# A change to a kernel

A Trainium2 kernel in raw Bass. Each change is traced through the code before it is run; then its result is given, and at the end why.

## The inputs

From the reference program:

~~~python
D_MODEL = 1024
BATCH = 1
SEQ = 128
DEPTH = 1
DEC_BATCH = 1
DEC_SEQ = 512
PAST_LEN = 128
GRID_W = 64
N_FOUR_GROUPS = 4
FOUR_GROUP = 128
FOUR_W = N_FOUR_GROUPS * FOUR_GROUP
N_HEADS = 4
HEAD_K = 128
HEAD_V = 128
HGRN_K_W = N_HEADS * HEAD_K
HGRN_V_W = N_HEADS * HEAD_V
D_FF = 2816
CHUNK = 32
N_MOD = 9
EPS = 1e-6
IN_COLS = FOUR_W + 3 * HGRN_K_W + 2 * HGRN_V_W + 2 * D_MODEL
kernel_name = "hybrid_fnet_hgrn2_macaron_diffusion_step"
_drawn_inputs = setup_inputs
def setup_inputs(seed: int = 0) -> dict:
    key = jax.random.key(seed)
    ks = jax.random.split(key, 17)
    n = jax.random.normal
    f32 = jnp.float32
    return {
        "x_prompt": n(ks[0], (BATCH, SEQ, D_MODEL), f32),
        "x_sample": n(ks[1], (DEC_BATCH, DEC_SEQ, D_MODEL), f32),
        "state_hgrn": 0.5 * n(ks[2], (DEC_BATCH, DEPTH, 2, N_HEADS, HEAD_K, HEAD_V), f32),
        "c": n(ks[3], (DEC_BATCH, D_MODEL), f32),
        "c_ctx": n(ks[4], (D_MODEL,), f32),
        "w_mod": 0.5 * D_MODEL ** -0.5 * n(ks[5], (DEPTH, D_MODEL, N_MOD * D_MODEL), f32),
        "b_mod": 0.01 * n(ks[6], (DEPTH, N_MOD * D_MODEL), f32),
        "norm_pre": 1.0 + 0.05 * n(ks[7], (DEPTH, 3, D_MODEL), f32),
        "norm_post": 1.0 + 0.05 * n(ks[8], (DEPTH, 3, D_MODEL), f32),
        "ffn_w_in": D_MODEL ** -0.5 * n(ks[9], (DEPTH, 2, D_MODEL, 2 * D_FF), f32),
        "ffn_w_out": D_FF ** -0.5 * n(ks[10], (DEPTH, 2, D_FF, D_MODEL), f32),
        "w_in": D_MODEL ** -0.5 * n(ks[11], (DEPTH, D_MODEL, IN_COLS), f32),
        "w_four": FOUR_W ** -0.5 * n(ks[12], (DEPTH, FOUR_W, D_MODEL), f32),
        "hgrn_gain": 1.0 + 0.05 * n(ks[13], (DEPTH, HGRN_V_W), f32),
        "w_hgrn": HGRN_V_W ** -0.5 * n(ks[14], (DEPTH, HGRN_V_W, D_MODEL), f32),
        "w_out": D_MODEL ** -0.5 * n(ks[15], (DEPTH, D_MODEL, D_MODEL), f32),
        "lb_logits": 0.5 * n(ks[16], (DEPTH + 1, 2, HGRN_K_W), f32),
    }
def setup_inputs(seed=0):
    import zlib
    import numpy as np
    out = dict(_drawn_inputs(seed))
    spreads = {}
    factors = {'state_hgrn': 8.0, 'norm_post': 3.451, 'hgrn_gain': 6.248}
    for name, (base, spread) in spreads.items():
        noise = np.random.default_rng([zlib.crc32(name.encode()), seed]).standard_normal(out[name].shape)
        drawn = base * np.exp(spread * noise) if base else spread * noise
        out[name] = __import__('jax').numpy.asarray(drawn.astype(out[name].dtype))
    for name, factor in factors.items():
        out[name] = (out[name] * factor).astype(out[name].dtype)
    return out
~~~

## The kernel

This version passes the check below. Parts that the changes do not touch are left out, as marked.

~~~python
import concourse.bass as bass
from concourse import mybir
P = 128
D = 1024
KT = D // P
CTX, LAT = 128, 512
T = CTX + LAT
HALF = T // 2
NCH = T // P
DFF = 2816
FT = DFF // P
NH = 4
NMOD = 9
EPS = 1e-6
# ... lines 15 to 19 left out
ACT = mybir.ActivationFunctionType
ALU = mybir.AluOpType
# ... lines 22 to 28 stand in the diff
    ("ffn1_out", KT // 2, [1] * 6),
]
# ... lines 31 to 36 stand in the diff
    def __init__(self, slabs, dmas, bodies, kinds):
        self.base, self.raw0, self.bodies, self.kinds = slabs, list(dmas), bodies, kinds
        self.per = len(kinds)
        self.raw_per = [16 * sum(k for n, k in enumerate(kinds) if n % 2 == s) for s in (0, 1)]
# ... lines 41 to 48 stand in the diff
def plan():
    out, slabs, dmas = {}, 0, [0, 0]
    for name, bodies, kinds in PHASES:
        ph = Phase(slabs, dmas, bodies, kinds)
# ... lines 53 to 56 left out
def hybrid_step_kernel(nc, x_prompt, x_sample, state_hgrn, c, c_ctx, w_mod, b_mod, norm_pre, norm_post,
                       ffn_w_in, ffn_w_out, w_in, w_four, hgrn_gain, w_hgrn, w_out, lb_logits,
                       t_const, t_dft, t_mask, y_prompt, y_sample, new_state):
    PLAN, NSLAB = plan()
    top = [(nc.sbuf_base + 31) // 32 * 32]
    def place(name, shape, dtype, at=None):
        size = mybir.dt.size(dtype)
        for n in shape[1:]:
            size *= n
        if at is None:
            at = top[0]
            top[0] = (at + size + 31) // 32 * 32
        return nc.alloc_sbuf_tensor_at(name, shape, dtype, offset=at)
# ... lines 70 to 78 left out
    Whi = [place(f"Whi{s}", [P, KT, P], fp32r) for s in (0, 1)]
    Wlo = [place(f"Wlo{s}", [P, KT, P], fp32r) for s in (0, 1)]
    TT = [place(f"TT{s}", [P, T], fp32) for s in (0, 1, 2)]
    ident = place("ident", [P, P + 2], fp32)
    ones_d = place("ones_d", [P, P], fp32)
    ones_h = place("ones_h", [P, P], fp32)
    VA = place("VA", [P, 120], fp32)
    VB = place("VB", [P, 36], fp32)
    MV = place("MV", [P, NMOD * KT, 2], fp32)
    Avec = place("Avec", [P, 3, KT, 2], fp32)
    Gvec = place("Gvec", [P, 3, KT, 2], fp32)
    LB = place("LB", [P, 6, 8], fp32)
    mask = place("mask", [P, 7, P], u8)
    S2 = place("S2", [P, KT, 32], fp32)
    assert top[0] <= nc.sbuf_usable_end, (top[0], nc.sbuf_usable_end)
    def tile_at(n):
        return mid_at + n * TB
# ... lines 96 to 103 left out
    BT = [place(f"BT{s}", [P, T], fp32, at=tile_at(n)) for s, n in enumerate((37, 38, 39, 40, 42, 43))]
    BH = BT[3:6]
    RS = place("RS", [P, T], fp32, at=tile_at(41))
# ... lines 107 to 120 stand in the diff
    Ohi = place("Ohi", [P, NH, T], fp32r, at=tile_at(8))
    Olo = place("Olo", [P, NH, T], fp32r, at=tile_at(12))
    MGhi = place("MGhi", [P, KT, T], fp32r, at=tile_at(16))
    MGlo = place("MGlo", [P, KT, T], fp32r, at=tile_at(24))
    PP = [nc.alloc_psum_tensor(f"PP{n}", [P, 2, 512], fp32) for n in range(4)]
    def halves(n):
        return PP[n][:, :, 0:HALF]
    def flat(n):
        return PP[n][:, :, :].rearrange("p a b -> p (a b)")
    def two(ap):
        return ap.rearrange("p (a b) -> p a b", a=2)
    sems = {}
    def sem(name):
        if name not in sems:
            sems[name] = nc.alloc_semaphore(name)
        return sems[name]
    raw_full = [sem("raw_full0"), sem("raw_full1")]
# ... lines 138 to 149 stand in the diff
    def _(sp):
        sp.dma_start(ident[:, :], t_const).then_inc(sem("const_in"), 16)
        sp.dma_start(rowsA[0:72, :], b_mod.rearrange("l (r q) -> (l r) q", q=P)).then_inc(sem("rows_in"), 16)
        sp.dma_start(rowsA[72:96, :], norm_pre.rearrange("l s (r q) -> (l s r) q", q=P)).then_inc(sem("rows_in"), 16)
        sp.dma_start(rowsA[96:120, :], norm_post.rearrange("l s (r q) -> (l s r) q", q=P)).then_inc(sem("rows_in"), 16)
        sp.dma_start(rowsB[0:4, :], hgrn_gain.rearrange("l (r q) -> (l r) q", q=P)).then_inc(sem("rows_in"), 16)
        sp.dma_start(rowsB[4:20, :], lb_logits.rearrange("l d (r q) -> (l d r) q", q=P)).then_inc(sem("rows_in"), 16)
        sp.dma_start(rowsB[20:28, :], c.rearrange("l (r q) -> (l r) q", q=P)).then_inc(sem("rows_in"), 16)
# ... lines 158 to 163 left out
        def load(ph, body, pos, parts, first=False):
            if not first:
                sp.wait_ge(lo_done, ph.slab(body, pos) - 1)
            for k0, kn, src in parts:
                sp.dma_start(raw[pos % 2][:, k0:k0 + kn, :], src).then_inc(raw_full[pos % 2], 16)
        def col(ap, start):
            return ap[:, :, bass.ds(start, P)]
        def ffn_in_pair(ph, w, j, first=False):
# ... lines 172 to 194 left out
        def load_ffn_out(f):
            ph = PLAN[f"ffn{f}_out"]
            w = ffn_w_out[0, f].rearrange("(k p) n -> p k n", p=P)
            with sp.Fori(0, ph.bodies) as j:
                for n2 in range(2):
                    for s, (k0, kn) in enumerate(OUT_SPLIT):
                        load(ph, j, 3 * n2 + s, [(0, kn, w[:, k0:k0 + kn, bass.ds(j * 2 * P + n2 * P, P)])])
# ... lines 202 to 208 stand in the diff
        ph = PLAN["mix_merge"]
        w4 = w_four[0].rearrange("(k p) n -> p k n", p=P)
# ... lines 211 to 217 left out
        ph = PLAN["mix_out"]
# ... lines 219 to 224 left out
        for part in range(2):
            sp.wait_ge(sem("out_tile"), 4 * (part + 1))
            cols = slice(512 * part, 512 * (part + 1))
# ... lines 228 to 232 left out
    def _(pool):
        def split_lo(first, count):
            with pool.Fori(0, count // 2) as j:
                for s in range(2):
                    pool.wait_ge(hi_done, j * 2 + (first + s + 1))
                    nc.gpsimd.tensor_tensor(Wlo[s][:, :, :], raw[s][:, :, :], Whi[s][:, :, :].bitcast(fp32),
                                            ALU.subtract).then_inc(lo_done, 1)
        def boundary(b):
            for n in range(1, KT, 2):
                pool.wait_ge(sem("y_scaled"), b * KT + n + 1)
# ... lines 243 to 249 stand in the diff
            first = until
    @block.tensor
    def _(pe):
        mm = nc.tensor.matmul
        def slab(ph, body, pos, rhs, outs, k_total=KT, first_slab=True, last_slab=True):
            pe.wait_ge(lo_done, ph.slab(body, pos) + 1)
            s = pos % 2
            count = {}
            last = None
            for k, ((hi, lo), out) in enumerate(zip(rhs, outs)):
                n = outs.count(out)
                seen = count.get(out, 0)
                count[out] = seen + 1
                for a, (w, x) in enumerate(((Whi[s], hi), (Whi[s], lo), (Wlo[s], hi))):
                    for half in range(2):
                        last = mm(PP[out][:, half, 0:HALF], w[:, k, :], x[:, half * HALF:(half + 1) * HALF],
                                  start=first_slab and seen == 0 and a == 0,
                                  stop=last_slab and seen == n - 1 and a == 2)
            last.then_inc(slab_done, 1)
        def first_slabs(ph, b):
            for s in range(2):
                pe.wait_ge(lo_done, ph.slab(0, s) + 1)
            for k in range(KT):
                pe.wait_ge(sem("h_ready"), b * KT + k + 1)
                hi, lo = h_tiles[k]
                for s in range(2):
                    for a, (w, x) in enumerate(((Whi[s], hi), (Whi[s], lo), (Wlo[s], hi))):
                        for half in range(2):
                            m = mm(PP[s][:, half, 0:HALF], w[:, k, :], x[:, half * HALF:(half + 1) * HALF],
                                   start=k == 0 and a == 0, stop=k == KT - 1 and a == 2)
                    if k == KT - 1:
                        m.then_inc(slab_done, 1)
        h_tiles = [(Hhi[:, k, :], Hlo[:, k, :]) for k in range(KT)]
        def stat(src, n, out, one, first=True, last=True):
            for half in range(2):
                m = mm(PP[out][:, half, 0:HALF], one[:, :], src[:, half * HALF:(half + 1) * HALF],
                       start=first, stop=last)
            return m
        def transpose(out, in_):
            k = in_.shape[0]
            return nc.tensor.transpose(out, in_, ident[0:k, 0:k])
# ... lines 291 to 365 left out
        def boundary(b, y0, last=False):
# ... lines 367 to 377 left out
            for n in range(KT):
                pe.wait_ge(sem("x_sq"), (b + 1) * KT + n + 1)
                stat(TT[n % 2], n, 3, ones_d, n == 0, n == KT - 1).then_inc(sem("x_stat"), 1)
# ... lines 381 to 420 stand in the diff
            pe.wait_ge(sem("v_im"), g + 1)
            if g:
# ... lines 423 to 430 stand in the diff
        ch_dft(0)
        pos_dft(2)
        ch_dft(1)
# ... lines 434 to 494 stand in the diff
            for n2 in range(2):
                pe.wait_ge(sem("ga_ready"), j * 2 + (n2 + 1))
# ... lines 497 to 502 stand in the diff
        ph = PLAN["mix_out"]
        mg = [(MGhi[:, k, :], MGlo[:, k, :]) for k in range(KT)]
        with pe.Fori(0, ph.bodies) as j:
# ... lines 506 to 513 left out
    def _(act):
        A = nc.scalar.activation
        def split_hi(ph, body, pos):
            act.wait_ge(raw_full[pos % 2], ph.raw_need(body, pos + 2))
            A(Whi[pos % 2][:, :, :], raw[pos % 2][:, :, :], ACT.Copy).then_inc(hi_done, 1)
        def slab_wait(ph, body, pos):
            act.wait_ge(slab_done, ph.slab(body, pos) + 1)
# ... lines 521 to 548 left out
        ph = PLAN["ffn0_in"]
# ... lines 550 to 552 left out
        def make_h(b):
# ... lines 554 to 558 left out
            def full(n):
# ... lines 560 to 562 left out
                for cond, t0, t1 in TOK:
                    m = A(BH[n % 3][:, t0:t1], BT[n % 3][:, t0:t1], ACT.Identity,
                          bias=MV[:, 3 * b * KT + n, cond:cond + 1], scale=Avec[:, b, n, cond:cond + 1])
# ... lines 566 to 620 left out
        def ffn_out(f, y0, last=False):
            ph = PLAN[f"ffn{f}_out"]
            bodies = ph.bodies - 1 if last else ph.bodies
# ... lines 624 to 630 left out
            if last:
                for n2 in range(2):
                    for s in range(3):
                        slab_wait(ph, bodies, 3 * n2 + s)
                        if 3 * n2 + s < 4:
                            split_hi(ph, bodies, 3 * n2 + s)
                    evac_y(bodies, n2, y0)
# ... lines 638 to 644 stand in the diff
        act.dma_start(maskf[:, :, :], t_mask).then_inc(sem("mask_in"), 16)
# ... lines 646 to 706 stand in the diff
                slab_wait(ph, j, 3 * n2)
                act.wait_ge(sem("mg_ready"), j * 2 + (n2 + 1))
                A(two(TT[0][:, :]), halves(0), ACT.Sigmoid).then_inc(sem("ga_ready"), 1)
                split_hi(ph, j, 3 * n2)
                slab_wait(ph, j, 3 * n2 + 1)
                A(two(TT[1][:, :]), halves(1), ACT.Sigmoid).then_inc(sem("gb_ready"), 1)
                split_hi(ph, j, 3 * n2 + 1)
                slab_wait(ph, j, 3 * n2 + 2)
# ... lines 715 to 718 left out
        ph = PLAN["mix_out"]
# ... lines 720 to 730 left out
    def _(dve):
        V = nc.vector
        chain = [0]
        def link(ins):
            chain[0] += 1
            ins.then_inc(sem("dve_chain"), 1)
            dve.wait_ge(sem("dve_chain"), chain[0])
# ... lines 738 to 745 left out
        V.memset(LB[:, 0, 4:5], 0.0).then_inc(sem("t_free"), 2)
# ... lines 747 to 833 left out
        def ffn_out(f, y0, last=False):
            ph = PLAN[f"ffn{f}_out"]
            link(V.memset(TT[2][:, :], 0.0))
            bodies = ph.bodies - 1 if last else ph.bodies
# ... lines 838 to 846 left out
        boundary(0)
# ... lines 848 to 888 stand in the diff
        def blocks(tensor, hd, array, h, side):
            return tensor[:, array, hd, :].rearrange("p (b c) -> p b c", c=2 * h)[:, :, side * h:(side + 1) * h]
# ... lines 891 to 947 stand in the diff
                dve.wait_ge(slab_done, ph.slab(j, 3 * n2 + 2) + 1)
                dve.wait_ge(sem("gb_ready"), j * 2 + (n2 + 2))
                V.tensor_tensor(two(TT[0][:, :]), two(TT[0][:, :]), halves(2), ALU.mult).then_inc(sem("branch_a"), 1)
                V.tensor_tensor(two(TT[1][:, :]), two(TT[1][:, :]), halves(3), ALU.mult).then_inc(sem("branch_b"), 1)
# ... lines 952 to 954 left out
                V.tensor_tensor(TT[2][:, :], TT[0][:, :], TT[1][:, :], ALU.add).then_inc(sem("mg_ready"), 1)
# ... lines 956 to 959 left out
        ph = PLAN["mix_out"]
# ... lines 961 to 965 left out
        dve.wait_ge(sem("state_out"), 32 * NH)
# ... lines 967 to 975 left out
def _tables():
# ... lines 977 to 985 left out
    row, col = t // 64, t % 64
# ... lines 987 to 990 left out
    mask = np.stack([(x >> k) == 1 for k in range(7)], axis=1)
# ... lines 992 to 1008 left out
~~~

## The check

Each version is built for the chip and then run in the instruction-level simulator with its race detector on. The run must end, and the outputs must be finite and agree with the reference within bounds. A version can fail by a data race, a semaphore race, a deadlock, NaN or inf, wrong values, a read of memory that it has not written, or a refusal by the build. The simulator fills memory that was never written with NaN and refuses most reads of bytes that still belong to an earlier tile.

## Change 1, to the kernel above

~~~diff
--- before.py
+++ after.py
@@ -22,7 +22,8 @@
 PHASES = [
     ("ffn0_in", FT, [1, 1]),
     ("ffn0_out", KT // 2, [1] * 6),
-    ("mix_in", 12, [1, 1]),
+    ("mix_heads", NH // 2, [1] * 10),
+    ("mix_u", NH // 2, [1, 1]),
     ("mix_merge", KT // 2, [1, 1, 2, 1, 1, 2]),
     ("mix_out", KT // 2, [1, 1]),
     ("ffn1_in", FT, [1, 1]),
@@ -31,6 +32,7 @@
 MOD_EARLY = 4
 MOD_LATE = NMOD * D // 512 - MOD_EARLY
 MOD_LATE_FREE = MOD_LATE
+HEAD_COLS = [512, 1024, 1536, 2048, 2560]
 KEYS = [(0, 0), (0, 1), (0, 2), (0, 3), (1, 0), (1, 2), (1, 3), (1, 4)]
 OUT_SPLIT = [(0, 8), (8, 7), (15, 7)]
 class Phase:
@@ -41,8 +43,7 @@
     def slab(self, body, pos):
         return body * self.per + (self.base + pos)
     def raw_need(self, body, pos):
-        if pos >= self.per:
-            body, pos = body + 1, pos - self.per
+        body, pos = body + pos // self.per, pos % self.per
         s = pos % 2
         within = 16 * sum(k for n, k in enumerate(self.kinds[:pos + 1]) if n % 2 == s)
         return body * self.raw_per[s] + (self.raw0[s] + within)
@@ -107,14 +108,20 @@
     OUTB = place("OUTB", [P, NCH, D], fp32, at=tile_at(0))
     Yhi = place("Yhi", [P, NH, T], fp32r, at=tile_at(0))
     Ylo = place("Ylo", [P, NH, T], fp32r, at=tile_at(4))
-    UT = place("UT", [P, NCH, 512], fp32, at=tile_at(8))
-    VRI = place("VRI", [P, 2, NH, T], fp32, at=tile_at(12))
-    DFT = place("DFT", [P, 4608], fp32, at=tile_at(20))
+    UT = [place(f"UT{g}", [P, NCH, P], fp32, at=tile_at(18 + 4 * g)) for g in range(NH)]
+    VRI = [place(f"VRI{g}", [P, 2, T], fp32, at=tile_at(n)) for g, n in enumerate((32, 34, 37, 40))]
+    DFTS = place("DFTS", [P, 512], fp32, at=tile_at(36))
+    DFTL = [[place(f"DFTL{part}{a}", [P, 512], fp32, at=tile_at(16 + 8 * part + 4 * (a // 2) + a % 2))
+             for a in range(4)] for part in range(2)]
     QD = place("QD", [P, 2, NH, T], fp32, at=tile_at(8))
     KD = place("KD", [P, 2, NH, T], fp32, at=tile_at(16))
     FD = place("FD", [P, 2, NH, T], fp32, at=tile_at(24))
     VT = place("VT", [P, NCH, 512], fp32, at=tile_at(32))
     GT = place("GT", [P, NH, T], fp32, at=tile_at(36))
+    AT = place("AT", [P, T], fp32, at=tile_at(0))
+    KX = [place(f"KX{n}", [P, T], fp32, at=tile_at(1 + n)) for n in range(2)]
+    OT = place("OT", [P, T], fp32, at=tile_at(3))
+    maskf = place("maskf", [P, 7, P], fp32, at=tile_at(4))
     KTOK = place("KTOK", [P, 8, P], fp32, at=tile_at(40))
     SV = place("SV", [P, 2, 4, P], fp32, at=tile_at(40) + 4096)
     SO = place("SO", [P, 2, P], fp32, at=tile_at(40) + 8192)
@@ -138,12 +145,12 @@
     hi_done, lo_done = sem("hi_done"), sem("lo_done")
     slab_done = sem("slab_done")
     TOK = [(0, 0, CTX), (1, CTX, T)]
-    KX = [TT[2], place("KX1", [P, T], fp32, at=tile_at(40))]
-    maskf = place("maskf", [P, 7, P], fp32, at=tile_at(40))
     def level_ap(tensor, hd, first, tokens, h):
         base = tensor[:, 0, hd, first:first + tokens]
         return bass.AP(base.tensor, base.offset,
                        [[2 * NH * T, P], [2 * h, tokens // (2 * h)], [NH * T + h, 2], [1, h]])
+    def pair_of(hd, lev):
+        return 2 + (hd + lev) % 2
     block_cm = nc.Block()
     block = block_cm.__enter__()
     @block.sync
@@ -202,7 +209,12 @@
         load_ffn_in(0)
         load_ffn_out(0)
         wi = w_in[0].rearrange("(k p) n -> p k n", p=P)
-        ph = PLAN["mix_in"]
+        ph = PLAN["mix_heads"]
+        with sp.Fori(0, ph.bodies) as hp:
+            for a in range(2):
+                for n, first_col in enumerate(HEAD_COLS):
+                    load(ph, hp, 5 * a + n, [(0, KT, col(wi, hp * 2 * P + (first_col + a * P)))])
+        ph = PLAN["mix_u"]
         with sp.Fori(0, ph.bodies) as j:
             for s in range(2):
                 load(ph, j, s, [(0, KT, col(wi, j * 2 * P + s * P))])
@@ -243,7 +255,7 @@
                 nc.gpsimd.tensor_tensor(XT[:, n, :], XT[:, n, :], BT[n % 6][:, :], ALU.add)\
                     .then_inc(sem("x_new1"), 1)
         first = 0
-        for b, name in enumerate(("mix_in", "ffn1_in", None)):
+        for b, name in enumerate(("mix_heads", "ffn1_in", None)):
             until = PLAN[name].base + 2 if name else NSLAB
             split_lo(first, until - first)
             boundary(b)
@@ -381,40 +393,112 @@
         ffn_in(0)
         ffn_out(0, 0)
         boundary(0, 0)
-        ph = PLAN["mix_in"]
-        def plain(first, bodies):
-            with pe.Fori(first, first + bodies) as j:
-                for s in range(2):
-                    pe.wait_ge(sem("t_free"), j * 2 + (s + 1))
-                    slab(ph, j, s, h_tiles, [s] * KT)
-        def transposed_slabs(j):
-            for s in range(2):
-                pe.wait_ge(sem("t_free"), j * 2 + (s + 1))
-                slab(ph, j, s, h_tiles, [s] * KT)
-        def transposes(j):
-            for s in range(2):
-                pe.wait_ge(sem("t_ready"), j * 2 + (s + 1))
-                for ch in range(NCH):
-                    m = transpose(flat(2 + s)[:, ch * P:(ch + 1) * P], TT[s][:, ch * P:(ch + 1) * P])
-                m.then_inc(sem("tok_T"), 1)
-        first_slabs(ph, 1)
-        transposes(0)
-        transposed_slabs(1)
-        transposes(1)
-        pe.wait_ge(sem("dft_in"), 16)
-        pe.wait_ge(sem("t_free"), 4 + 2)
+        heads, first = PLAN["mix_heads"], PLAN["mix_heads"].base
+        def quarter(i, part):
+            s = i % 2
+            if part == 0:
+                pe.wait_ge(lo_done, first + i + 1)
+                pe.wait_ge(sem("t_free"), i + 1)
+            for k in (2 * part, 2 * part + 1):
+                hi, lo = h_tiles[k]
+                for a, (w, x) in enumerate(((Whi[s], hi), (Whi[s], lo), (Wlo[s], hi))):
+                    for half in range(2):
+                        m = mm(PP[s][:, half, 0:HALF], w[:, k, :], x[:, half * HALF:(half + 1) * HALF],
+                               start=k == 0 and a == 0, stop=k == KT - 1 and a == 2)
+            if part == 3:
+                m.then_inc(slab_done, 1)
+        def token_major(i):
+            s = i % 2
+            pe.wait_ge(sem("t_ready"), i + 1)
+            for ch in range(NCH):
+                m = transpose(flat(s)[:, ch * P:(ch + 1) * P], TT[s][:, ch * P:(ch + 1) * P])
+            m.then_inc(sem("tok_T"), 1)
+        def diagonal(hd):
+            pe.wait_ge(sem("ks_ready"), hd + 1)
+            if hd:
+                pe.wait_ge(sem("o_std"), hd)
+            for ch in range(NCH):
+                cols = slice(ch * P, (ch + 1) * P)
+                m = mm(flat(pair_of(hd, 0))[:, cols], KX[0][:, cols], QD[:, 0, hd, cols], start=True, stop=True)
+            m.then_inc(sem("lev_mm"), 1)
+        def level(hd, lev):
+            pe.wait_ge(sem("kx_ready"), 7 * hd + lev)
+            pe.wait_ge(sem("upd_done"), 8 * hd + lev)
+            if lev == 1:
+                if hd:
+                    pe.wait_ge(sem("o_full"), hd)
+            elif lev == 2:
+                pe.wait_ge(sem("at_start"), hd + 1)
+            else:
+                pe.wait_ge(sem("at_done"), 7 * hd + lev - 2)
+            for ch in range(NCH):
+                m = mm(flat(pair_of(hd, lev))[:, ch * P:(ch + 1) * P], KX[lev % 2][:, ch * P:(ch + 1) * P],
+                       level_ap(QD, hd, ch * P, P, 1 << (lev - 1)), start=True, stop=True)
+            m.then_inc(sem("lev_mm"), 1)
+        def keys_to_tokens(hd):
+            pe.wait_ge(sem("upd_done"), 8 * hd + 8)
+            pe.wait_ge(sem("at_done"), 7 * hd + 6)
+            for e, (d, ch) in enumerate(KEYS):
+                m = transpose(flat(pair_of(hd, 0))[:, e * P:(e + 1) * P], KD[:, d, hd, ch * P:(ch + 1) * P])
+            m.then_inc(sem("kT"), 1)
+        def key_values(hd):
+            pe.wait_ge(sem("ktok"), hd + 1)
+            pe.wait_ge(sem("t_free"), 5 * hd + 4 + 2)
+            pe.wait_ge(sem("at_done"), 7 * hd + 7)
+            for e, (d, ch) in enumerate(KEYS):
+                m = mm(flat(pair_of(hd, 1))[:, e * P:(e + 1) * P], KTOK[:, e, :], VT[:, ch, hd * P:(hd + 1) * P],
+                       start=True, stop=True)
+            m.then_inc(sem("kv_mm"), 1)
+        def outputs(hd):
+            pe.wait_ge(sem("sv_done"), hd + 1)
+            for ch in range(NCH):
+                out = flat(pair_of(hd, 0))[:, ch * P:(ch + 1) * P]
+                m = mm(out, VT[:, ch, hd * P:(hd + 1) * P], AT[:, ch * P:(ch + 1) * P], start=True, stop=ch == 0)
+                if ch:
+                    mm(out, SV[:, 0, ch - 1, :], QD[:, 1, hd, ch * P:(ch + 1) * P], start=False, stop=False)
+                    m = mm(out, SV[:, 1, 4 - ch, :], QD[:, 0, hd, ch * P:(ch + 1) * P], start=False, stop=True)
+            m.then_inc(sem("o_mm"), 1)
+        def output_stat(hd):
+            pe.wait_ge(sem("o_sq"), hd + 1)
+            stat(OT, 0, pair_of(hd, 1), ones_h).then_inc(sem("o_stat"), 1)
+        first_slabs(heads, 1)
+        for h in range(NH + 1):
+            for t in range(20 if h < NH else 16):
+                if h or t >= 8:
+                    quarter(5 * h + t // 4, t % 4)
+                if h and t % 2 and t <= 11:
+                    level(h - 1, (t + 3) // 2)
+                if h and t == 12:
+                    keys_to_tokens(h - 1)
+                if h and t == 13:
+                    key_values(h - 1)
+                if h and t == 15:
+                    outputs(h - 1)
+                if h and t == 16:
+                    output_stat(h - 1)
+                if h < NH and t == 17:
+                    diagonal(h)
+                if h < NH and t == 18:
+                    token_major(5 * h + 3)
+                if h < NH and t == 19:
+                    level(h, 1)
+                if h == NH and t >= 5 and t % 4 == 1:
+                    token_major(5 * NH + (t - 5) // 4)
+        output_stat(NH - 1)
+        token_major(5 * NH + 3)
+        pe.wait_ge(sem("dft_in"), 16 * 9)
+        pe.wait_ge(sem("t_free"), 24 + 2)
+        pe.wait_ge(sem("o_full"), NH)
         def pos_dft(g):
             if g >= 2:
                 pe.wait_ge(sem("v_re"), g - 1)
                 pe.wait_ge(sem("v_im"), g - 1)
             pr, bank = 2 * (g % 2), g % 2
-            u = lambda ch: UT[:, ch, g * P:(g + 1) * P]
-            mm(PP[pr][:, 0, 0:P], u(0), DFT[:, 256:384], start=True, stop=True)
-            mm(PP[pr][:, 0, P:2 * P], u(0), DFT[:, 384:512], start=True, stop=True)
+            mm(PP[pr][:, 0, 0:P], UT[g][:, 0, :], DFTS[:, 256:384], start=True, stop=True)
+            mm(PP[pr][:, 0, P:2 * P], UT[g][:, 0, :], DFTS[:, 384:512], start=True, stop=True)
             for part, out in ((0, PP[pr][:, 1, :]), (1, PP[1][:, bank, :])):
                 for a in range(4):
-                    at = 512 + part * 2048 + a * 512
-                    m = mm(out, u(1 + a), DFT[:, at:at + 512], start=a == 0, stop=a == 3)
+                    m = mm(out, UT[g][:, 1 + a, :], DFTL[part][a][:, :], start=a == 0, stop=a == 3)
             m.then_inc(sem("v_ready"), 1)
         def ch_dft(g):
             pe.wait_ge(sem("v_re"), g + 1)
@@ -423,8 +507,8 @@
                 pe.wait_ge(sem("ylo_done"), g)
             for half in range(2):
                 cols = slice(half * HALF, (half + 1) * HALF)
-                mm(PP[3][:, half, 0:HALF], DFT[:, 0:P], VRI[:, 0, g, cols], start=True, stop=False)
-                m = mm(PP[3][:, half, 0:HALF], DFT[:, P:2 * P], VRI[:, 1, g, cols], start=False, stop=True)
+                mm(PP[3][:, half, 0:HALF], DFTS[:, 0:P], VRI[g][:, 0, cols], start=True, stop=False)
+                m = mm(PP[3][:, half, 0:HALF], DFTS[:, P:2 * P], VRI[g][:, 1, cols], start=False, stop=True)
             m.then_inc(sem("yf_ready"), 1)
         pos_dft(0)
         pos_dft(1)
@@ -434,61 +518,6 @@
         pos_dft(3)
         ch_dft(2)
         ch_dft(3)
-        plain(2, 6)
-        pe.wait_ge(sem("ylo_done"), 4)
-        with pe.Fori(8, 10) as j:
-            transposed_slabs(j)
-            transposes(j)
-        plain(10, 2)
-        pe.wait_ge(sem("t_free"), 24 + 2)
-        for hp in range(NH // 2):
-            heads = (2 * hp, 2 * hp + 1)
-            for lev in range(8):
-                for a, hd in enumerate(heads):
-                    if lev:
-                        pe.wait_ge(sem("kx_ready"), 14 * hp + 2 * (lev - 1) + a + 1)
-                    if lev == 1:
-                        pe.wait_ge(sem("at_start"), 2 * hp + a + 1)
-                    elif lev > 1:
-                        pe.wait_ge(sem("at_done"), 14 * hp + 2 * (lev - 2) + a + 1)
-                    for ch in range(NCH):
-                        out = flat(a)[:, ch * P:(ch + 1) * P]
-                        if lev == 0:
-                            q = QD[:, 0, hd, ch * P:(ch + 1) * P]
-                            mm(out, KD[:, 0, hd, ch * P:(ch + 1) * P], q, start=True, stop=False)
-                            m = mm(out, KD[:, 1, hd, ch * P:(ch + 1) * P], q, start=False, stop=True)
-                        else:
-                            h = 1 << (lev - 1)
-                            m = mm(out, KX[a][:, ch * P:(ch + 1) * P], level_ap(QD, hd, ch * P, P, h),
-                                   start=True, stop=True)
-                    m.then_inc(sem("lev_mm"), 1)
-            for a, hd in enumerate(heads):
-                pe.wait_ge(sem("upd_done"), 16 * hp + 14 + a + 1)
-                if hd:
-                    pe.wait_ge(sem("ktok"), hd)
-                for e, (d, ch) in enumerate(KEYS):
-                    m = transpose(flat(2)[:, e * P:(e + 1) * P], KD[:, d, hd, ch * P:(ch + 1) * P])
-                m.then_inc(sem("kT"), 1)
-                pe.wait_ge(sem("ktok"), hd + 1)
-                if hd:
-                    pe.wait_ge(sem("sv_done"), hd)
-                for e, (d, ch) in enumerate(KEYS):
-                    m = mm(flat(3)[:, e * P:(e + 1) * P], KTOK[:, e, :], VT[:, ch, hd * P:(hd + 1) * P],
-                           start=True, stop=True)
-                m.then_inc(sem("kv_mm"), 1)
-                pe.wait_ge(sem("sv_done"), hd + 1)
-                pe.wait_ge(sem("at_done"), 14 * hp + 12 + a + 1)
-                for ch in range(NCH):
-                    out = flat(a)[:, ch * P:(ch + 1) * P]
-                    m = mm(out, VT[:, ch, hd * P:(hd + 1) * P], TT[a][:, ch * P:(ch + 1) * P],
-                           start=True, stop=ch == 0)
-                    if ch:
-                        mm(out, SV[:, 0, ch - 1, :], QD[:, 1, hd, ch * P:(ch + 1) * P], start=False, stop=False)
-                        m = mm(out, SV[:, 1, 4 - ch, :], QD[:, 0, hd, ch * P:(ch + 1) * P], start=False, stop=True)
-                m.then_inc(sem("o_mm"), 1)
-                pe.wait_ge(sem("o_sq"), hd + 1)
-                stat(TT[2], 0, 2, ones_h).then_inc(sem("o_stat"), 1)
-                pe.wait_ge(sem("o_done"), hd + 1)
         ph = PLAN["mix_merge"]
         fh = [(Yhi[:, k, :], Ylo[:, k, :]) for k in range(NH)] + [(Ohi[:, k, :], Olo[:, k, :]) for k in range(NH)]
         with pe.Fori(0, ph.bodies) as j:
@@ -497,6 +526,8 @@
                 slab(ph, j, 3 * n2, h_tiles, [0] * KT)
                 pe.wait_ge(sem("gb_ready"), j * 2 + (n2 + 1))
                 slab(ph, j, 3 * n2 + 1, h_tiles, [1] * KT)
+                pe.wait_ge(sem("ylo_done"), NH)
+                pe.wait_ge(sem("o_done"), NH)
                 pe.wait_ge(sem("branch_b"), j * 2 + (n2 + 1))
                 slab(ph, j, 3 * n2 + 2, fh, [2] * NH + [3] * NH)
         pe.wait_ge(sem("mg_done"), KT + 1)
@@ -638,7 +669,6 @@
         make_h(0)
         ffn_in(0)
         ffn_out(0, 0)
-        act.dma_start(DFT[:, :], t_dft).then_inc(sem("dft_in"), 16)
         boundary(0)
         make_h(1)
         act.wait_ge(sem("h_ready"), 2 * KT)
@@ -646,61 +676,104 @@
         def fourier_re(g):
             act.wait_ge(sem("v_ready"), g + 1)
             pr = 2 * (g % 2)
-            A(VRI[:, :, g, 0:P], PP[pr][:, 0, 0:2 * P].rearrange("p (a b) -> p a b", a=2), ACT.Copy)
-            A(VRI[:, 0, g, P:T], PP[pr][:, 1, :], ACT.Copy).then_inc(sem("v_re"), 1)
+            A(VRI[g][:, :, 0:P], PP[pr][:, 0, 0:2 * P].rearrange("p (a b) -> p a b", a=2), ACT.Copy)
+            A(VRI[g][:, 0, P:T], PP[pr][:, 1, :], ACT.Copy).then_inc(sem("v_re"), 1)
         def fourier_hi(g):
             act.wait_ge(sem("yf_ready"), g + 1)
             A(two(Yhi[:, g, :]), halves(3), ACT.Copy).then_inc(sem("yhi_done"), 1)
-        ph = PLAN["mix_in"]
-        for i in range(24):
-            s, section = i % 2, i // NH
-            slab_wait(ph, i // 2, s)
+        heads = PLAN["mix_heads"]
+        def evac_slab(i):
+            s = i % 2
+            act.wait_ge(slab_done, heads.base + i + 1)
             act.wait_ge(sem("t_free"), i + 1)
-            func = ACT.Copy if section in (0, 4) else ACT.Sigmoid
+            func = ACT.Copy if i >= 5 * NH or i % 5 == 3 else ACT.Sigmoid
             A(two(TT[s][:, :]), halves(s), func).then_inc(sem("t_ready"), 1)
-            split_hi(ph, i // 2, s)
-            if i == 3:
-                for g in range(NH):
-                    fourier_re(g)
-                    if g >= 1:
-                        fourier_hi(g - 1)
-                fourier_hi(NH - 1)
-        for hp in range(NH // 2):
-            for a in range(2):
-                act.wait_ge(sem("lev_mm"), 16 * hp + a + 1)
-                A(TT[a][:, :], flat(a)[:, 0:T], ACT.Copy).then_inc(sem("at_start"), 1)
-            act.wait_ge(sem("mask_set"), 1)
-            for lev in range(1, 8):
-                h = 1 << (lev - 1)
-                for a in range(2):
-                    act.wait_ge(sem("upd_done"), 16 * hp + 2 * (lev - 1) + a + 1)
-                    if lev > 1:
-                        act.wait_ge(sem("lev_mm"), 16 * hp + 2 * (lev - 1) + a + 1)
-                    A(KX[a][:, :].rearrange("p (b e c) -> p b e c", e=2, c=h), level_ap(KD, 2 * hp + a, 0, T, h),
-                      ACT.Copy).then_inc(sem("kx_ready"), 1)
-            for a in range(2):
-                hd = 2 * hp + a
-                for d in range(2):
-                    act.dma_start(SV[:, d, 0, :], state_hgrn[0, 0, d, hd]).then_inc(sem("state_in"), 16)
-                act.wait_ge(sem("kT"), hd + 1)
-                for bank in range(2):
-                    m = A(KTOK[:, 4 * bank:4 * bank + 4, :], PP[2][:, bank, :].rearrange("p (a b) -> p a b", a=4),
-                          ACT.Copy)
-                m.then_inc(sem("ktok"), 1)
-                act.wait_ge(sem("kv_mm"), hd + 1)
+            split_hi(heads, 0, i)
+        def level_keys(hd, lev):
+            if lev == 1:
+                act.wait_ge(sem("ks_ready"), hd + 1)
                 if hd:
-                    act.wait_ge(sem("state_out"), 32 * hd)
-                A(SO[:, 0, :], PP[3][:, 0, 0:P], ACT.Copy)
-                A(SO[:, 1, :], PP[3][:, 1, 0:P], ACT.Copy).then_inc(sem("so_ready"), 1)
-                act.wait_ge(sem("so_ready"), hd + 1)
-                for d in range(2):
-                    act.dma_start(new_state[0, 0, d, hd], SO[:, d, :]).then_inc(sem("state_out"), 16)
-                act.wait_ge(sem("o_mm"), hd + 1)
-                A(TT[2][:, :], flat(a)[:, 0:T], ACT.Square).then_inc(sem("o_sq"), 1)
-                act.wait_ge(sem("o_stat"), hd + 1)
-                A(two(TT[2][:, :]), halves(2), ACT.Sqrt, bias=EPS).then_inc(sem("o_std"), 1)
-                act.wait_ge(sem("o_full"), hd + 1)
-                A(Ohi[:, hd, :], TT[2][:, :], ACT.Copy).then_inc(sem("o_hi"), 1)
+                    act.wait_ge(sem("lev_mm"), 8 * hd)
+            else:
+                act.wait_ge(sem("upd_done"), 8 * hd + lev)
+                act.wait_ge(sem("lev_mm"), 8 * hd + lev - 1)
+            h = 1 << (lev - 1)
+            A(KX[lev % 2][:, :].rearrange("p (b e c) -> p b e c", e=2, c=h), level_ap(KD, hd, 0, T, h),
+              ACT.Copy).then_inc(sem("kx_ready"), 1)
+        def load_states(hd):
+            for d in range(2):
+                act.dma_start(SV[:, d, 0, :], state_hgrn[0, 0, d, hd]).then_inc(sem("state_in"), 16)
+        def token_keys(hd):
+            act.wait_ge(sem("kT"), hd + 1)
+            for bank in range(2):
+                m = A(KTOK[:, 4 * bank:4 * bank + 4, :],
+                      PP[pair_of(hd, 0)][:, bank, :].rearrange("p (a b) -> p a b", a=4), ACT.Copy)
+            m.then_inc(sem("ktok"), 1)
+        def context_states(hd):
+            act.wait_ge(sem("kv_mm"), hd + 1)
+            if hd:
+                act.wait_ge(sem("state_out"), 32 * hd)
+            pr = pair_of(hd, 1)
+            A(SO[:, :, :], PP[pr][:, :, 0:P], ACT.Copy).then_inc(sem("so_ready"), 1)
+            act.wait_ge(sem("so_ready"), hd + 1)
+            for d in range(2):
+                act.dma_start(new_state[0, 0, d, hd], SO[:, d, :]).then_inc(sem("state_out"), 16)
+        def output_square(hd):
+            act.wait_ge(sem("o_mm"), hd + 1)
+            if hd:
+                act.wait_ge(sem("o_done"), hd)
+            A(OT[:, :], flat(pair_of(hd, 0))[:, 0:T], ACT.Square).then_inc(sem("o_sq"), 1)
+            if hd + 1 < NH:
+                load_states(hd + 1)
+        def output_std(hd):
+            act.wait_ge(sem("o_stat"), hd + 1)
+            A(two(OT[:, :]), halves(pair_of(hd, 1)), ACT.Sqrt, bias=EPS).then_inc(sem("o_std"), 1)
+        def output_hi(hd):
+            act.wait_ge(sem("o_full"), hd + 1)
+            A(Ohi[:, hd, :], OT[:, :], ACT.Copy).then_inc(sem("o_hi"), 1)
+        load_states(0)
+        for h in range(NH + 1):
+            if h == NH - 1:
+                act.wait_ge(sem("o_done"), 2)
+                act.dma_start(DFTS[:, :], t_dft[:, 0:512]).then_inc(sem("dft_in"), 16)
+                for part in range(2):
+                    for a in range(4):
+                        at = 512 + part * 2048 + a * 512
+                        act.dma_start(DFTL[part][a][:, :], t_dft[:, at:at + 512]).then_inc(sem("dft_in"), 16)
+            if h:
+                level_keys(h - 1, 3)
+            evac_slab(5 * h)
+            if h:
+                level_keys(h - 1, 4)
+                level_keys(h - 1, 5)
+            evac_slab(5 * h + 1)
+            if h:
+                level_keys(h - 1, 6)
+                level_keys(h - 1, 7)
+            evac_slab(5 * h + 2)
+            if h:
+                token_keys(h - 1)
+                context_states(h - 1)
+            if h < NH:
+                level_keys(h, 1)
+            evac_slab(5 * h + 3)
+            if h:
+                output_square(h - 1)
+                output_std(h - 1)
+            if h < NH:
+                act.wait_ge(sem("lev_mm"), 8 * h + 1)
+                A(AT[:, :], flat(pair_of(h, 0))[:, 0:T], ACT.Copy).then_inc(sem("at_start"), 1)
+            if h:
+                output_hi(h - 1)
+            if h < NH:
+                evac_slab(5 * h + 4)
+                level_keys(h, 2)
+        act.wait_ge(sem("o_done"), NH)
+        for g in range(NH):
+            fourier_re(g)
+            if g >= 1:
+                fourier_hi(g - 1)
+        fourier_hi(NH - 1)
         ph = PLAN["mix_merge"]
         with act.Fori(0, ph.bodies) as j:
             for n2 in range(2):
@@ -848,41 +921,11 @@
         make_h(1)
         def fourier_im(g):
             dve.wait_ge(sem("v_ready"), g + 1)
-            V.tensor_copy(VRI[:, 1, g, P:T], PP[1][:, g % 2, :]).then_inc(sem("v_im"), 1)
+            V.tensor_copy(VRI[g][:, 1, P:T], PP[1][:, g % 2, :]).then_inc(sem("v_im"), 1)
         def fourier_lo(g):
             dve.wait_ge(sem("yhi_done"), g + 1)
             V.tensor_tensor(two(Ylo[:, g, :]), halves(3), two(Yhi[:, g, :]).bitcast(fp32), ALU.subtract)\
                 .then_inc(sem("ylo_done"), 1)
-        ph = PLAN["mix_in"]
-        for i in range(24):
-            s, section, hd = i % 2, i // NH, i % NH
-            if section in (0, 4):
-                dve.wait_ge(sem("tok_T"), (0 if section == 0 else 4) + hd + 1)
-                dst = UT if section == 0 else VT
-                V.tensor_copy(dst[:, :, hd * P:(hd + 1) * P],
-                              flat(2 + s)[:, 0:T].rearrange("p (a b) -> p a b", a=NCH)).then_inc(sem("t_free"), 1)
-            elif section in (1, 5):
-                dve.wait_ge(sem("t_ready"), i + 1)
-                dst = QD[:, 0, hd, :] if section == 1 else GT[:, hd, :]
-                m = V.tensor_tensor(two(dst), two(TT[s][:, :]), halves(s), ALU.mult)
-                if section == 1:
-                    link(m)
-                    m = V.tensor_copy(QD[:, 1, hd, :], QD[:, 0, hd, :])
-                m.then_inc(sem("t_free"), 1)
-            else:
-                dve.wait_ge(sem("t_ready"), i + 1)
-                d = section - 2
-                col = d * NH + hd
-                link(V.tensor_scalar(FD[:, 1 - d, hd, :], TT[s][:, :], LB[:, 5, col:col + 1], LB[:, 4, col:col + 1],
-                                     ALU.mult, ALU.add))
-                V.tensor_scalar(KD[:, d, hd, :], FD[:, 1 - d, hd, :], -1.0, 1.0, ALU.mult, ALU.add)\
-                    .then_inc(sem("t_free"), 1)
-            if i == 3:
-                for g in range(NH):
-                    fourier_im(g)
-                    if g >= 1:
-                        fourier_lo(g - 1)
-                fourier_lo(NH - 1)
         dve.wait_ge(sem("mask_in"), 16)
         V.tensor_copy(mask[:, :, :], maskf[:, :, :]).then_inc(sem("mask_set"), 1)
         dve.wait_ge(sem("mask_set"), 1)
@@ -891,57 +934,109 @@
         def totals(hd, array, h, side):
             ap = blocks(FD, hd, array, h, side)[:, :, 0:1]
             return ap.to_broadcast([P, T // (2 * h), h]) if h > 1 else ap
-        for hp in range(NH // 2):
-            for lev in range(8):
-                for a in range(2):
-                    hd = 2 * hp + a
-                    dve.wait_ge(sem("lev_mm"), 16 * hp + 2 * lev + a + 1)
-                    if lev == 0:
-                        V.tensor_tensor(QD[:, :, hd, :], QD[:, :, hd, :], FD[:, :, hd, :], ALU.mult)\
-                            .then_inc(sem("upd_done"), 1)
-                        continue
-                    h = 1 << (lev - 1)
-                    if lev == 1:
-                        dve.wait_ge(sem("at_start"), 2 * hp + a + 1)
-                    dve.wait_ge(sem("upd_done"), 16 * hp + 2 * (lev - 1) + a + 1)
-                    V.tensor_tensor(blocks(QD, hd, 0, h, 0), blocks(QD, hd, 0, h, 0), totals(hd, 0, h, 1), ALU.mult)
-                    V.tensor_tensor(blocks(QD, hd, 1, h, 1), blocks(QD, hd, 1, h, 1), totals(hd, 1, h, 0), ALU.mult)
-                    V.tensor_tensor(blocks(KD, hd, 0, h, 0), blocks(KD, hd, 0, h, 0), totals(hd, 1, h, 1), ALU.mult)
-                    link(V.tensor_tensor(blocks(KD, hd, 1, h, 1), blocks(KD, hd, 1, h, 1), totals(hd, 0, h, 0),
-                                         ALU.mult))
-                    tot = FD[:, :, hd, :].rearrange("p d (b c) -> p d b c", c=2 * h)
-                    V.tensor_tensor(tot[:, :, :, 0], tot[:, :, :, 0], tot[:, :, :, h], ALU.mult)\
-                        .then_inc(sem("upd_done"), 1)
-                    if lev > 1:
-                        dve.wait_ge(sem("at_done"), 14 * hp + 2 * (lev - 2) + a + 1)
-                    V.copy_predicated(TT[a][:, :].rearrange("p (a b) -> p a b", a=NCH),
-                                      mask[:, lev - 1:lev, :].to_broadcast([P, NCH, P]),
-                                      flat(a)[:, 0:T].rearrange("p (a b) -> p a b", a=NCH))\
-                        .then_inc(sem("at_done"), 1)
-            for a in range(2):
-                hd = 2 * hp + a
-                dve.wait_ge(sem("state_in"), 32 * (hd + 1))
-                dve.wait_ge(sem("so_ready"), hd + 1)
-                for e in range(3):
-                    m = V.scalar_tensor_tensor(SV[:, 0, e + 1, :], SV[:, 0, e, :],
-                                               FD[:, 1, hd, (e + 1) * P:(e + 1) * P + 1],
-                                               flat(3)[:, (e + 1) * P:(e + 2) * P], ALU.mult, ALU.add)
+        def gated(i, dst):
+            dve.wait_ge(sem("t_ready"), i + 1)
+            V.tensor_tensor(two(dst), two(TT[i % 2][:, :]), halves(i % 2), ALU.mult).then_inc(sem("t_free"), 1)
+        def gate_and_keys(i, d):
+            hd = i // 5
+            dve.wait_ge(sem("t_ready"), i + 1)
+            at = d * NH + hd
+            link(V.tensor_scalar(FD[:, 1 - d, hd, :], TT[i % 2][:, :], LB[:, 5, at:at + 1], LB[:, 4, at:at + 1],
+                                 ALU.mult, ALU.add))
+            V.tensor_scalar(KD[:, d, hd, :], FD[:, 1 - d, hd, :], -1.0, 1.0, ALU.mult, ALU.add)\
+                .then_inc(sem("t_free"), 1)
+            dve.wait_ge(sem("t_free"), i + 3)
+        def token_copy(i, dst):
+            dve.wait_ge(sem("tok_T"), i // 5 + 1 if i < 5 * NH else i - 4 * NH + 1)
+            V.tensor_copy(dst, flat(i % 2)[:, 0:T].rearrange("p (a b) -> p a b", a=NCH)).then_inc(sem("t_free"), 1)
+        def update(hd, lev):
+            h = 1 << (lev - 1)
+            dve.wait_ge(sem("lev_mm"), 8 * hd + lev + 1)
+            dve.wait_ge(sem("upd_done"), 8 * hd + lev)
+            V.tensor_tensor(blocks(KD, hd, 0, h, 0), blocks(KD, hd, 0, h, 0), totals(hd, 1, h, 1), ALU.mult)
+            V.tensor_tensor(blocks(KD, hd, 1, h, 1), blocks(KD, hd, 1, h, 1), totals(hd, 0, h, 0), ALU.mult)
+            V.tensor_tensor(blocks(QD, hd, 0, h, 0), blocks(QD, hd, 0, h, 0), totals(hd, 0, h, 1), ALU.mult)
+            link(V.tensor_tensor(blocks(QD, hd, 1, h, 1), blocks(QD, hd, 1, h, 1), totals(hd, 1, h, 0), ALU.mult))
+            tot = FD[:, :, hd, :].rearrange("p d (b c) -> p d b c", c=2 * h)
+            V.tensor_tensor(tot[:, :, :, 0], tot[:, :, :, 0], tot[:, :, :, h], ALU.mult)\
+                .then_inc(sem("upd_done"), 1)
+            if lev == 1:
+                dve.wait_ge(sem("at_start"), hd + 1)
+            else:
+                dve.wait_ge(sem("at_done"), 7 * hd + lev - 1)
+            V.copy_predicated(AT[:, :].rearrange("p (a b) -> p a b", a=NCH),
+                              mask[:, lev - 1:lev, :].to_broadcast([P, NCH, P]),
+                              flat(pair_of(hd, lev))[:, 0:T].rearrange("p (a b) -> p a b", a=NCH))\
+                .then_inc(sem("at_done"), 1)
+        def carry_states(hd):
+            dve.wait_ge(sem("state_in"), 32 * (hd + 1))
+            dve.wait_ge(sem("so_ready"), hd + 1)
+            kv = flat(pair_of(hd, 1))
+            for e in range(3):
+                V.scalar_tensor_tensor(SV[:, 0, e + 1, :], SV[:, 0, e, :], FD[:, 1, hd, (e + 1) * P:(e + 1) * P + 1],
+                                       kv[:, (e + 1) * P:(e + 2) * P], ALU.mult, ALU.add)
+                m = V.scalar_tensor_tensor(SV[:, 1, e + 1, :], SV[:, 1, e, :],
+                                           FD[:, 0, hd, (4 - e) * P:(4 - e) * P + 1],
+                                           kv[:, (7 - e) * P:(8 - e) * P], ALU.mult, ALU.add)
+                if e < 2:
                     link(m)
-                    m = V.scalar_tensor_tensor(SV[:, 1, e + 1, :], SV[:, 1, e, :],
-                                               FD[:, 0, hd, (4 - e) * P:(4 - e) * P + 1],
-                                               flat(3)[:, (7 - e) * P:(8 - e) * P], ALU.mult, ALU.add)
-                    if e < 2:
-                        link(m)
-                    else:
-                        m.then_inc(sem("sv_done"), 1)
-                dve.wait_ge(sem("o_std"), hd + 1)
-                link(V.reciprocal(TT[2][:, :], TT[2][:, :]))
-                link(V.tensor_tensor(TT[2][:, :], TT[2][:, :], flat(a)[:, 0:T], ALU.mult))
-                V.scalar_tensor_tensor(TT[2][:, :], TT[2][:, :], VB[:, hd:hd + 1], GT[:, hd, :], ALU.mult, ALU.mult)\
-                    .then_inc(sem("o_full"), 1)
-                dve.wait_ge(sem("o_hi"), hd + 1)
-                V.tensor_tensor(Olo[:, hd, :], TT[2][:, :], Ohi[:, hd, :].bitcast(fp32), ALU.subtract)\
-                    .then_inc(sem("o_done"), 1)
+                else:
+                    m.then_inc(sem("sv_done"), 1)
+        def output_norm(hd):
+            dve.wait_ge(sem("o_std"), hd + 1)
+            link(V.reciprocal(OT[:, :], OT[:, :]))
+            link(V.tensor_tensor(OT[:, :], OT[:, :], flat(pair_of(hd, 0))[:, 0:T], ALU.mult))
+            V.scalar_tensor_tensor(OT[:, :], OT[:, :], VB[:, hd:hd + 1], GT[:, hd, :], ALU.mult, ALU.mult)\
+                .then_inc(sem("o_full"), 1)
+        def output_lo(hd):
+            dve.wait_ge(sem("o_hi"), hd + 1)
+            V.tensor_tensor(Olo[:, hd, :], OT[:, :], Ohi[:, hd, :].bitcast(fp32), ALU.subtract)\
+                .then_inc(sem("o_done"), 1)
+        for h in range(NH + 1):
+            if h:
+                update(h - 1, 1)
+                gated(5 * h - 1, GT[:, h - 1, :])
+                update(h - 1, 2)
+                update(h - 1, 3)
+            if h < NH:
+                gated(5 * h, QD[:, 0, h, :])
+            if h:
+                update(h - 1, 4)
+            if h == NH:
+                token_copy(5 * NH, UT[0][:, :, :])
+            if h:
+                update(h - 1, 5)
+            if h < NH:
+                gate_and_keys(5 * h + 1, 0)
+                link(V.tensor_tensor(QD[:, 1, h, :], QD[:, 0, h, :], FD[:, 1, h, :], ALU.mult))
+            if h:
+                update(h - 1, 6)
+            if h == NH:
+                token_copy(5 * NH + 1, UT[1][:, :, :])
+            if h:
+                update(h - 1, 7)
+            if h < NH:
+                gate_and_keys(5 * h + 2, 1)
+                V.tensor_tensor(KX[0][:, :], KD[:, 0, h, :], KD[:, 1, h, :], ALU.add).then_inc(sem("ks_ready"), 1)
+            if h:
+                carry_states(h - 1)
+            if h == NH:
+                token_copy(5 * NH + 2, UT[2][:, :, :])
+            if h:
+                output_norm(h - 1)
+            if h < NH:
+                dve.wait_ge(sem("lev_mm"), 8 * h + 1)
+                V.tensor_tensor(QD[:, 0, h, :], QD[:, 0, h, :], FD[:, 0, h, :], ALU.mult).then_inc(sem("upd_done"), 1)
+            if h:
+                output_lo(h - 1)
+            if h < NH:
+                token_copy(5 * h + 3, VT[:, :, h * P:(h + 1) * P])
+        token_copy(5 * NH + 3, UT[3][:, :, :])
+        for g in range(NH):
+            fourier_im(g)
+            if g >= 1:
+                fourier_lo(g - 1)
+        fourier_lo(NH - 1)
         ph = PLAN["mix_merge"]
         with dve.Fori(0, ph.bodies) as j:
             for n2 in range(2):
~~~

### Trace

1. Hunks in order.
 - PHASES: `mix_in` becomes `mix_heads` (2 bodies of 10 slabs) and `mix_u` (2 of 2).
 - `HEAD_COLS` is new, and `raw_need` uses a division.
 - Placement: UT, VRI and DFT are split into tiles. AT, KX, OT and maskf move to tiles 0 to 5.
 - `pair_of` is added; it alternates PP[2] and PP[3].
 - The SP loads run per head, and Pool takes the new phase name.
 - PE gets an interleaved schedule of `quarter`, `level`, `outputs` and the rest, then the DFT. The merge gains two waits.
 - ACT and DVE get matching schedules. The DFT load moves to h = 3 as nine DMAs.

2. Slab arithmetic. Does the weight stream keep its parity and count? 20 + 4 = 24 slabs, as before. `split_hi(heads, 0, i)` calls `raw_need(0, i + 2)`. For i = 8 this is body 1, pos 0. For i = 18 it is body 2, pos 0, which is mix_u slab 0. For i = 23 it is body 2, pos 5; its odd count is 20 + 3 loads, namely 10 from heads, 2 from u and 1 from merge pos 1. All kinds reached are 1, so the sums agree. Columns 512, 1024, 1536, 2048, 2560 are the old sections 1 to 5, and u is column 0.

3. `t_free` starts at 2. DVE consumes in the order 5h, 5h+1, 5h+2, 5h+3, and then 5h+4 in the next trip as `gated(5 * h - 1, ...)`. That is slab order, so `t_free >= i + 1` means slab i-2 is consumed, both for TT[i%2] and for PP[i%2]. `token_major` transposes into PP[s] itself. It waits `t_ready >= i + 1`, after ACT's read, and the next `quarter` there waits for the token copy.

4. First trip, h = 0.
 - `first_slabs` does slabs 0 and 1; quarters do 2, 3 and 4.
 - DVE: gated(0) gives t_free 3, gate(1) 4, gate(2) 5, then ks_ready 1.
 - ACT: evac 0, 1, 2, then `level_keys(0, 1)`, evac 3.
 - PE t=17 diagonal makes lev_mm 1. ACT copies AT; DVE multiplies QD, so upd_done is 1.
 - t=18 token_major(3) needs t_ready 4, which evac 3 gives. t=19 level 1 needs kx_ready 1 and upd_done 1. Nothing waits backwards.

5. Middle trip, h = 1. Does PE block on something behind itself?
 - t=0 quarter 5 needs t_free 6, from token_copy(3).
 - t=1 level 2 needs kx_ready 2, which needs update(0,1), lev_mm 2 and at_start 1.
 - t=4 quarter 6 needs t_free 7, from gated(4), ahead of update 2. t=8 quarter 7 needs 8, from gated(5), which needs evac 5 after `level_keys(0, 3)`.
 - t=12 keys_to_tokens needs upd_done 8. t=13 key_values needs ktok. t=15 outputs needs sv_done; carry needs so_ready, which ACT gives after kv_mm.
 - t=16 output_stat needs o_sq; t=17 diagonal(1) needs o_std 1, and ACT reaches `output_std` before its wait for lev_mm 9. t=19 needs o_full 1. The trip closes.

6. Last trip, h = 4. token_major(20) at t=5 needs evac 20, after level_keys(3,3). t=8 quarter 22 needs t_free 23, from token_copy(20), placed after update 4, whose matmul was at t=5. t=12 quarter 23 needs 24, from token_copy(21) after update 6. evac 23 needs slab 23, finished at t=15 ahead of outputs. output_stat(3) and token_major(23) follow the loop. tok_T reaches 4 in the heads, then 5 to 8, as `i - 4 * NH + 1` says. No cycle.

7. PSUM pairs. Pair 0 of head hd holds diagonal, levels 2, 4, 6, keys, outputs. Each writer's wait covers the last reader: at_start for level 2, `7 * hd + lev - 2` after that, at_done 6 for the keys, sv_done (after ktok) for outputs. Pair 1 holds levels 1, 3, 5, 7, kv, stat: at_done 7 before kv; sv_done and so_ready precede stat. Across heads, diagonal(hd) reuses pair 1 of hd-1 and waits `o_std`; level 1 reuses pair 0 and waits `o_full`, after the last DVE read. ACT reads kv before so_ready and DVE after it, so the two do not meet in a bank. Start flags: output groups run one after another, so a clear by a later `start` hits only finished sums; the PSUM page of the Trainium skill says bits are cleared, not data.

8. KX. DVE writes KX[0] for head h after update(h-1,7), which waited lev_mm 8h, past level 6. ACT's lev 1 into KX[1] waits `8 * hd`, past level 7. Later levels wait `8 * hd + lev - 1`, which covers matmul lev-2. update(lev) changes KD and QD only after lev_mm 8hd+lev+1, so both that level's matmul and its key copy have ended. AT is rewritten by ACT after o_mm of the previous head.

9. DVE read-after-write. The DVE page warns that program order does not cover it. QD[:,1] reads QD[:,0] and FD: FD is linked and `t_free >= i + 3` covers gated. KX's sum is behind the same wait. Updates start with `upd_done`, and the QD step is linked before `tot`. Norm steps are linked. The last carry pair increments sv_done, which PE waits.

10. Tile overlaps.
 - DFTL sits at 16, 17, 20, 21, 24, 25, 28, 29: KD and FD of heads 0 and 1. DFTS at 36 is GT head 0. The DMAs wait o_done 2, after every such use.
 - UT at 18, 22, 26, 30 is head 2's KD and FD, written in trip 4 and, for UT[3], right after the loop, all after carry(2).
 - VRI covers VT (32 to 35), GT 1 and 2, and KTOK plus the first SV bytes (40, 41). Its writers follow o_done 4 or v_ready, and PE waits `o_full` NH first. SO at +8192 is untouched.
 - Ohi and Olo on QD of the same head follow o_mm. Yhi over AT, KX, OT follows o_done 4.
 - maskf at 4 and 5 is copied to `mask` long before Ylo.

11. Earlier state load: SV row 0 lies on RS and BT[4]. `load_states(0)` follows `h_ready` at 2*KT. The increments of h_ready are in lines left out; a ready hi/lo tile implies its BH source was read. Later loads follow o_mm(hd), after carry(hd) waited state_in, so increments stay ordered.

12. Merge. PP[0] and PP[1] last readers end by v_re and v_im 4, which ch_dft(3) waited. The new ylo_done and o_done waits guard fh and PP[3]. dft_in waits the full 144. Each vector operation has at most one PSUM tensor; the SO copy reads two banks in one strided access. Values: (KD0 + KD1) times q equals the former two-matmul sum.

13. No fault stands. The riskiest access is DFTL and UT over KD and FD while head 3 still runs; `act.wait_ge(sem("o_done"), 2)` closes the DMA part. Remaining doubt lies in the unseen boundary lines. The forecast is a pass.

Verdict before the run: it passes the check (chance of passing: 83 in 100).

### Result

The version passed the check.

## Why change 1 passed

A near version failed with a data race:

~~~text
RaceCondition: Single-core race (core 0)
READ(raw0_55) without proper synchronization with prior op WRITE(raw0_55) that updates raw_full0 to 720, but this READ only waited on raw_full0 >= 704. The prior op is SDMA packets on HWDGE queue of SP (qSPDynamicHW) engines 0,1,2,3,4,5,6,7,8,9,10,11,12,13,14,15 (#116 on engine 0).
[cut]
~~~

From that version to this one:

~~~diff
--- before.py
+++ after.py
@@ -44,6 +44,5 @@
         return body * self.per + (self.base + pos)
     def raw_need(self, body, pos):
-        if pos >= self.per:
-            body, pos = body + 1, pos - self.per
+        body, pos = body + pos // self.per, pos % self.per
         s = pos % 2
         within = 16 * sum(k for n, k in enumerate(self.kinds[:pos + 1]) if n % 2 == s)
~~~

The easiest place to break is the weight stream's load count. ACT calls `split_hi(heads, 0, i)` with a flat index up to 23, so `raw_need(0, i + 2)` gets positions up to 25 while `mix_heads` has ten per body. The line `body, pos = body + pos // self.per, pos % self.per` carries any number of bodies.

The near version carried at most one. Position 20 (i = 18) became body 1, position 10. Since `self.kinds[:11]` holds only ten entries, the sum is 80 + 80 = 160 past `raw0`, against 2 · 80 + 16 = 176 with the division. The earlier phases put 22 + 12 loads on each parity, which is 544. `plan` is partly left out, but 544 + 160 = 704 and 544 + 176 = 720 are exactly the two numbers in the message. The reader is therefore likely ACT's copy out of `raw[0]` at i = 18, one load early.

The rule comes from the message: a read that is ordered by its engine's own wait on the DMA's semaphore must wait for the value that the last write's increment reaches. The DMA page agrees that only the full count means the data has landed. The division holds past the phase's end because the positions reached in `mix_u` and the start of `mix_merge` all have kind 1.

The trace in hindsight. The forecast was right. Step 2 decided it: it took `raw_need` to position 20 and found "body 2, pos 0", the value whose absence raced in the near version.

Step 2 is false in "Its odd count is 20 + 3 loads": the count is 10 + 3 = 13, namely 10 from the heads, 2 from u and 1 from the merge. Its conclusion stands.

Step 11 rested on left-out lines for the early state load over RS and `BT[4]`, and step 13 left the boundary lines open. The pass settles both for the simulator's race detector; on a chip they are not run. Step 13 named the tile overlaps as the riskiest access, while the near run shows that the load count was an equally narrow place.

To carry over. When a loop passes a flat index to a helper that turns positions into semaphore counts, evaluate the helper at the first position two bodies on and at the last one, and compare with the number of loads issued.
